# A change to a kernel

A Trainium2 kernel in raw Bass. Each change is traced through the code before it is run; then its result is given, and at the end why.

## The inputs

From the reference program:

~~~python
D_MODEL = 1024
BATCH = 1
SEQ = 256
DEPTH = 2
HG_HEADS = 4
HG_DK = 128
HG_DV = 128
HG_WIDTH = HG_HEADS * HG_DV
HG_CHUNK = 64
DA_HEADS = 4
DA_HEAD_DIM = 64
DA_V_DIM = 2 * DA_HEAD_DIM
DA_WIDTH = DA_HEADS * DA_V_DIM
Q_BLOCK = 128
D_FF = 2816
N_EXPERTS = 8
TOP_K = 2
D_FF_EXPERT = 3584
N_DENSE = (DEPTH + 1) // 2
N_MOE = DEPTH // 2
ADA_CHUNKS = 6
EPS = 1e-6
IN_SIZES = (HG_HEADS * HG_DK, HG_HEADS * HG_DK, HG_WIDTH, HG_WIDTH,
            DA_HEADS * 2 * DA_HEAD_DIM, DA_HEADS * 2 * DA_HEAD_DIM, DA_WIDTH,
            D_MODEL, D_MODEL)
D_IN = sum(IN_SIZES)
MLA_HEADS = 8
MLA_NOPE_DIM = 64
MLA_ROPE_DIM = 32
MLA_V_DIM = 64
MLA_Q_RANK = 384
MLA_KV_RANK = 256
MLA_QK_DIM = MLA_NOPE_DIM + MLA_ROPE_DIM
MOBA_HEADS = 8
MOBA_HEAD_DIM = 64
MOBA_WIDTH = MOBA_HEADS * MOBA_HEAD_DIM
MOBA_BLOCK = 256
MOBA_TOPK = 3
MOBA_Q_CHUNK = 16
CONV_CH = 512
CONV_WIDTH = 31
FFN_CONV_WIDTH = 3
ATTN_Q_BLOCK = 128
ROPE_THETA = 10000.0
NORM_EPS = 1e-6
N_BRANCH = 3
def setup_inputs(seed=0):
    out = dict(first_inputs(seed))
    for name, value in second_inputs(seed + 1).items():
        if name != "x":
            out[name + "_2"] = value
    return out
def setup_inputs(seed=0):
    import zlib
    import numpy as np
    out = dict(_drawn_inputs(seed))
    spreads = {}
    factors = {'hgrn_norm_g': 4.047,
     'da_qnorm_g': 4.707,
     'da_knorm_g': 4.013,
     'da_subln_g': 4.055,
     'b_mod_2': 3.053,
     'mix_norm_g_2': 6.86,
     'mla_q_norm_g_2': 8.0,
     'mla_kv_norm_g_2': 8.0,
     'mla_qn_nope_g_2': 8.0,
     'mla_qn_rope_g_2': 8.0,
     'mla_kn_nope_g_2': 8.0,
     'mla_kn_rope_g_2': 8.0,
     'moba_qn_g_2': 8.0,
     'moba_kn_g_2': 8.0,
     'conv_dw_b_2': 8.0,
     'conv_ln_g_2': 8.0,
     'conv_ln_b_2': 8.0,
     'b_conv_pw2_2': 8.0,
     'ffn_norm_g_2': 3.091,
     'ffn_dw_b_2': 7.153}
    for name, (base, spread) in spreads.items():
        noise = np.random.default_rng([zlib.crc32(name.encode()), seed]).standard_normal(out[name].shape)
        drawn = base * np.exp(spread * noise) if base else spread * noise
        out[name] = __import__('jax').numpy.asarray(drawn.astype(out[name].dtype))
    for name, factor in factors.items():
        out[name] = (out[name] * factor).astype(out[name].dtype)
    return out
~~~

## The kernel

This version passes the check below. Parts that the changes do not touch are left out, as marked.

~~~python
from contextlib import ExitStack
import math
import numpy as np
import concourse.bass as bass
from concourse import mybir
ALU = mybir.AluOpType
ACT = mybir.ActivationFunctionType
F32 = mybir.dt.float32
I32 = mybir.dt.int32
AX = mybir.AxisListType
P = 128
T = 256
D = 1024
DK = D // P
# ... lines 15 to 23 left out
RING = 4
# ... lines 25 to 32 left out
    at, n = {}, 0
    def put(name, width):
        nonlocal n
        at[name] = (n, width)
# ... lines 37 to 51 left out
    at, n = {}, 0
    def put(name, width):
        nonlocal n
        at[name] = (n, width)
# ... lines 56 to 62 left out
    at, n = constant_map()
# ... lines 64 to 92 left out
def make_plan():
    plan, state = [], {"chunk": 0, "bank": 0, "side": 0, "ada": 0, "fence": 0}
    def chunk(name, idx, width):
        c = dict(id=(name,) + tuple(idx), n=state["chunk"], slot=state["chunk"] % RING, name=name, idx=idx, width=width)
        state["chunk"] += 1
        return c
    def unit(parts, rhs, evac, load, free, mode="F", tile=0, ready=(), after=()):
        u = dict(kind="unit", g=state["bank"], bank=state["bank"] % GBANKS, parts=parts, rhs=rhs, evac=evac,
                 load=load, free=free, mode=mode, tile=tile, ready=ready, after=after)
# ... lines 102 to 107 left out
    def fence():
        state["fence"] += 1
        return dict(kind="fence", n=state["fence"])
    def adas(layer, lo, hi):
        out = []
        for a in range(lo, hi):
            out.append(dict(kind="ada", n=state["ada"], layer=layer, a=a))
            state["ada"] += 1
        return out
    def f_units(name, idx, kt, cols, rhs, evacs, ready=()):
        c = chunk(name, idx, kt * cols)
        n = len(evacs)
        return [unit([(c, kt, cols, 256 * j, 0)], rhs, evacs[j], [c] if j == 0 else [], [c] if j == n - 1 else [],
                     ready=ready) for j in range(n)]
# ... lines 122 to 124 left out
    def merge(units, sides, lead=0, every=1):
        out, i, n = [], 0, -1
        for u in units:
            out.append(u)
            n += u["kind"] == "unit"
            if u["kind"] == "unit" and n >= lead and (n - lead) % every == 0 and i < len(sides):
                out.append(sides[i])
                i += 1
        return out + sides[i:]
    def spread(items, extra):
        out, i, n = [], 0, 0
        units = sum(it["kind"] == "unit" for it in items)
        for it in items:
            out.append(it)
            if it["kind"] == "unit":
                n += 1
                while i * units < n * len(extra):
                    out.append(extra[i])
                    i += 1
        return out
    def norm(src, nt, gain, dst, inv, total=False, mat="ones", const=1.0, post=None, needs=()):
        return side("norm", src=src, nt=nt, gain=gain, dst=dst, inv=inv, total=total, mat=mat, const=const,
                    post=post, needs=list(needs))
    def modulate(layer, pre, gname, shift, scale):
        return side("modcols", gain=f"{pre}_{gname}", shift=shift, scale=scale, layer=layer), \
            norm("x", 8, "A", "h", 1.0 / D, total=True, post=("shift", layer, shift))
# ... lines 151 to 162 left out
    def evac(kind, *args):
        return (kind,) + args
    def glu_units(name, pre, nu, evacs):
        out = []
        for i in range(nu):
            c = chunk(name, pre + (i,), SLOT)
            ea, eb = evacs(i)
            out.append(unit([(c, DK, 512, 0, 0)], "h", ea, [c], []))
            out.append(unit([(c, DK, 512, 256, 0)], "h", eb, [], [c]))
        return out
    def down_units(name, pre, kt, rhs, evacs):
        out, half, ready = [], kt // 2, [("evac", state["bank"] - 1)]
        for i in range(4):
            cs = [chunk(name, pre + (i, k), half * 256) for k in range(2)]
            out.append(unit([(cs[0], half, 256, 0, 0), (cs[1], half, 256, 0, half)], rhs, evacs(i), cs, cs,
                            ready=ready))
        return out
    plan.append(side("start", needs=[]))
    for i in range(4):
        plan.append(dict(kind="first_mod", i=i, load=[chunk("first_mods", (i,), SLOT)]))
    for l in range(2):
# ... lines 184 to 186 left out
        plan.append(fence())
        w = "w_in1"
        z = f_units(w, (l, 1), DK, 512, "h", [evac("act", "Copy", "z", u) for u in range(2)])
        q = f_units(w, (l, 0), DK, 512, "h", [evac("act", "Copy", "q", u) for u in range(2)])
        cv = chunk(w, (l, 2), SLOT)
        v = t_units(cv, DK, 512, 0, "h", [evac("act", "Copy", "v", u) for u in range(2)], [cv])
        hg = f_units(w, (l, 3), DK, 512, "h", [evac("act", "Silu", "hg", u) for u in range(2)])
        dq = f_units(w, (l, 4), DK, 512, "h", [evac("act", "Copy", "dq", u) for u in range(2)])
        dk = f_units(w, (l, 5), DK, 512, "h", [evac("act", "Copy", "dk", u) for u in range(2)])
        cd = chunk(w, (l, 6), SLOT)
        dv = t_units(cd, DK, 512, 0, "h", [evac("act", "Copy", "dv", u) for u in range(2)], [cd])
        gates = []
        for i in range(4):
            gates += f_units(w, (l, 7 + i), DK, 512, "h",
                             [evac("act", "Sigmoid", "ga" if i < 2 else "gb", 2 * (i % 2) + u) for u in range(2)])
        sides = [side("hg_prep", layer=l, needs=[("evac", z[1]["g"])])]
        sides += [side("hg_level", level=n, needs=[("evac", q[1]["g"])] if n == 0 else [])
                  for n in (0,) + LEVELS + (128,)]
        sides += [side("hg_out", needs=[("evac", v[1]["g"])])]
        sides += [norm("z", 4, f"{pre}_hg_g", "z", 1.0 / 128, post=("mul", "hg"), needs=[("evac", hg[1]["g"])])]
        pa = f_units("w_pa", (l,), 4, 1024, "z", [evac("gate", "ga", u, 0) for u in range(4)],
                     ready=[("side_done", sides[-1]["s"])])
        pa[0]["after"] = [("evac", gates[-1]["g"])]
        sides += [norm("dq", 4, f"{pre}_qn_g", "dq", 1.0 / 64, mat="blk64", needs=[("evac", dk[1]["g"])])]
        sides += [norm("dk", 4, f"{pre}_kn_g", "dk", 1.0 / 64, mat="blk64"), side("lam", layer=l, needs=[])]
        sides += with_needs(attention("diff", "dv"), [("evac", dv[1]["g"])])
        sides += [norm("dq", 4, f"{pre}_sub_g", "dq", 1.0 / 128, const=1.0 - LAM_INIT[l])]
        items = merge(z + q + v + hg + dq + dk + dv + gates + pa, sides, lead=2)
        plan.extend(spread(items, rest))
        plan.append(fence())
        items = f_units("w_pb", (l,), 4, 1024, "dq", [evac("gate", "gb", u, 1) for u in range(4)])
        plan.extend(items)
        plan.append(fence())
        for i in range(2):
            plan.extend(f_units("w_o1", (l, i), DK, 512, "h", [evac("resid", l, 16, 2 * i + u) for u in range(2)]))
        plan.append(fence())
        plan.extend(modulate(l, pre, "ffn_g", 24, 32))
        if l == 0:
            plan.append(fence())
            items = glu_units("f13", (), FF_U, lambda i: (evac("glu_a", i), evac("glu_b", i)))
            plan.extend(spread(items, adas(1, 5, 20)))
            plan.append(fence())
            plan.extend(spread(down_units("f2", (), 22, "hid", lambda i: evac("resid", l, 40, i)),
                               adas(1, 20, 24)))
            plan.append(fence())
        else:
            plan.append(side("router", needs=[]))
            plan.append(fence())
            plan.append(dict(kind="experts"))
            plan.append(fence())
    for l in range(2):
        pre, L = f"b{l}", 2 + l
        plan.extend(modulate(L, pre, "mix_g", 0, 8))
        if l == 0:
            plan.append(side("rope_tables", needs=[]))
        plan.append(fence())
        w = "w_in2"
        lat = f_units(w, (l, 0), DK, 512, "h", [evac("act", "Copy", "lat", u) for u in range(2)])
        lat += f_units("w_in2x", (l,), DK, 256, "h", [evac("act", "Copy", "lat", 2)])
        mq = f_units(w, (l, 1), DK, 512, "h", [evac("act", "Copy", "mq", u) for u in range(2)])
        mk = f_units(w, (l, 2), DK, 512, "h", [evac("act", "Copy", "mk", u) for u in range(2)])
        cv = chunk(w, (l, 3), SLOT)
# ... lines 249 to 259 stand in the diff
        uq = f_units("w_uq", (l,), 3, 768, "ql",
                     [evac("act", "Copy", "qn", 0), evac("act", "Copy", "qn", 1), evac("act", "Copy", "qp", 0)],
                     ready=ready)
        ck = chunk("w_ukv", (l,), 2 * 1024)
        kn = [unit([(ck, 2, 1024, 256 * j, 0)], "kl", evac("act", "Copy", "kn", j), [ck] if j == 0 else [], [],
                   ready=ready) for j in range(2)]
        va = t_units(ck, 2, 1024, 512, "kl", [evac("act", "Copy", "va", u) for u in range(2)], [], ready=ready)
        sides = lat_norms
        sides += [norm("kr", 1, f"{pre}_kr_g", "kr", 1.0 / 32, mat="blk32", post=("rope", "32"))]
        sides += [norm("mq", 4, f"{pre}_bq_g", "mq", 1.0 / 64, mat="blk64", post=("rope", "64"),
# ... lines 270 to 276 stand in the diff
        sides += [norm("kn", 4, f"{pre}_kn_g", "kn", 1.0 / 64, mat="blk64")]
        sides += [norm("qp", 2, f"{pre}_qr_g", "qp", 1.0 / 32, mat="blk32", post=("rope", "32"))]
        mla = attention_steps()
        sides += [attention_step("mla", "va", mla, n) for n in range(8)]
        sides += [side("center", layer=l, needs=[])]
        sides += [norm("ca", 4, f"{pre}_ln_g", "ca", 1.0 / 512, total=True, post=("silu", f"{pre}_ln_b"))]
        conv_over = sides[-1]["s"]
        sides += [attention_step("mla", "va", mla, n) for n in range(8, 10)]
        outs = f_units("w_moba", (l,), 4, 1024, "mq", [evac("gate", "g1", u, 0) for u in range(4)],
                       ready=[("side_done", moba_over)])
# ... lines 287 to 293 stand in the diff
            items = spread(items[:ahead], adas(2, 20, 24) + adas(3, 0, 4)) + items[ahead:]
        plan.extend(items)
        plan.append(fence())
        plan.extend(f_units("w_mla", (l,), 4, 1024, "qn", [evac("gate", "g0", u, 1) for u in range(4)]))
        plan.append(fence())
        for i in range(2):
            plan.extend(f_units("w_o2", (l, i), DK, 512, "h", [evac("resid", L, 16, 2 * i + u) for u in range(2)]))
        plan.append(fence())
        plan.extend(modulate(L, pre, "ffn_g", 24, 32))
        plan.append(fence())
        items = glu_units("up", (l,), FF_U, lambda i: (evac("fir_a", l, i), evac("fir_b", l, i)))
        if l == 0:
            items = spread(items, adas(3, 4, 19))
        plan.extend(items)
        plan.append(fence())
        items = down_units("down", (l,), 22, "hid", lambda i: evac("resid", L, 40, i))
        if l == 0:
            items = spread(items, adas(3, 19, 24))
        plan.extend(items)
        plan.append(fence())
    plan.append(dict(kind="end"))
    return plan
def tensor_order(steps):
    out, held = [], []
    def let(all_of_them):
        while held:
            out.append(held.pop(0))
            if not all_of_them and out[-1][1] == "sums":
                return
    for it in steps:
        if it["kind"] == "unit":
            for key in it["ready"]:
                if key[0] == "side_done" and any(h["s"] <= key[1] for h, _ in held):
                    let(True)
            out.append((it, None))
            let(False)
        elif it["kind"] in SIDES:
            if it["kind"] == "norm" and it["post"] and it["post"][0] == "rope":
                held.append((it, "sums"))
                held.append((it, "turned"))
            else:
                held.append((it, None))
        elif it["kind"] in ("ada", "first_mod", "conv"):
            out.append((it, None))
        else:
            let(True)
            out.append((it, None))
    let(True)
    return out
class Book:
    def __init__(self):
        self.known, self.whole = {}, {}
        self.restart()
    def restart(self):
        self.at, self.count = {}, {}
class Count:
    def __init__(self, name, book):
        self.name, self.book = name, book
# ... lines 352 to 359 left out
        self.book.at[key] = (name, self.book.count.get(name, 0))
    def at(self, *key):
        return self.book.known[key][1] if key in self.book.known else 0
# ... lines 363 to 371 left out
    def at(self, *key, last_round=False):
        name, count = self.book.known.get(key, (self.name, 1))
        per = self.book.whole.get(name, 1)
        if last_round or name.startswith("round_slot"):
            return self.n * per + count
        return self.n * per + count + per
    def now(self):
        return self.n * self.share() + self.share() + self.book.count.get(self.name, 0)
def build(nc, arrays, out, book, ccols, ccons):
# ... lines 381 to 383 left out
    with ExitStack() as ctx:
        def sb(name, shape, dt=F32):
            return ctx.enter_context(nc.sbuf_tensor(name, shape, dt))
        xT = sb("xT", [P, 8, T])
        hT = sb("hT", [P, 8, T])
        ring = sb("ring", [P, RING, SLOT])
# ... lines 390 to 401 left out
        def region(off, nt, w=T):
            return work[:, off:off + nt * w].rearrange("p (a b) -> p a b", b=w)
        R = {"x": xT[:, :, :], "h": hT[:, :, :]}
        off = 0
        for name, nt in (("q", 4), ("z", 4), ("hg", 4), ("dq", 4), ("dk", 4), ("ga", 8), ("gb", 8)):
            R[name] = region(off, nt)
            off += nt * T
# ... lines 409 to 419 left out
        R["lat"] = region(off, 6)
        R["ql"], R["kl"], R["kr"] = region(off, 3), region(off + 3 * T, 2), region(off + 5 * T, 1)
        R["ca"] = region(off, 4)
        off += 6 * T
        for name, nt in (("mq", 4), ("mk", 4), ("gates", 24), ("qn", 4), ("kn", 4), ("qp", 2)):
            R[name] = region(off, nt)
            off += nt * T
        R["g0"], R["g1"], R["g2"] = R["gates"][:, 0:8, :], R["gates"][:, 8:16, :], R["gates"][:, 16:24, :]
        for name in ("mv", "va"):
# ... lines 429 to 444 left out
        picked = region(off, DK, P)
# ... lines 446 to 456 left out
        now4 = small[:, 144:148]
        passes = sb("passes", [P, 1], I32)
        R["fir"] = region(44 * T, 8)
        assert 52 * T <= temp2 - 1024
        R["conv_gate"] = R["gates"][:, 22:24, :]
        def temps(s_item):
            base = temp2 if s_item.get("block2") else hb
            sq = region(base, 8)
            return sq, region(base + 2048, 4), region(base + 3072, 4), region(base, 4)
        def soft(s_item):
            base = (temp2 + 4096) if s_item.get("block2") else hb + 4096
            return (work[:, base:base + 512].rearrange("p (c n) -> p c n", c=2),
                    work[:, base + 512:base + 1024].rearrange("p (c n) -> p c n", c=2),
                    work[:, base + 1024:base + 1536])
        block2 = False
        for it in plan:
            if it["kind"] == "rope_tables":
                block2 = True
            it["block2"] = block2
        def col(name, i=0, n=1):
            o, w = colat[name]
            assert i + n <= w
            return cols[:, o + i:o + i + n]
        def con(name, i=0, n=None):
            o, w = conat[name]
            return cons[:, o + i:o + (i + n if n else w)]
        def gbank(b):
            return psum[:, b, :].rearrange("p (a t) -> p a t", t=T)
        def sbank(i):
            return psum[:, GBANKS + i, :]
        ada_bank = psum[:, 7, :]
        def sem(name):
            return ctx.enter_context(nc.semaphore(name))
        tensor_done, scalar_done = sem("tensor_done"), sem("scalar_done")
        vector_done, gpsimd_done = sem("vector_done"), sem("gpsimd_done")
        columns_loaded, inputs_loaded, stored = sem("columns_loaded"), sem("inputs_loaded"), sem("stored")
        slot_loaded = [sem(f"slot{i}_loaded") for i in range(RING)]
        mod_loaded = [sem(f"mod{i}_loaded") for i in range(2)]
        done = {"PE": tensor_done, "ACT": scalar_done, "DVE": vector_done, "POOL": gpsimd_done}
        book.restart()
        vector_pass = sem("vector_pass")
        tensor_round, scalar_round, vector_round = sem("tensor_round"), sem("scalar_round"), sem("vector_round")
        rounds = {"round_PE": tensor_round, "round_ACT": scalar_round, "round_DVE": vector_round}
        round_loaded = [sem(f"round_slot{i}_loaded") for i in range(RING)]
        cut = [i for i, it in enumerate(plan) if it["kind"] == "experts"]
        before, after = (plan[:cut[0]], plan[cut[0] + 1:]) if cut else (plan, [])
        block = ctx.enter_context(nc.Block())
        @block.sync
        def _(sp):
            w = Count("SP", book)
            used, fences = {}, []
            sp.dma_start(cols[:, :], ccols).then_inc(columns_loaded, w.step(("columns",), of="columns", by=16))
            def first_loads():
                sp.dma_start(xT[:, :, :], arrays["xT"]).then_inc(inputs_loaded, w.step(of="inputs", by=16))
                sp.dma_start(cons[:, :], ccons).then_inc(inputs_loaded, w.step(of="inputs", by=16))
                sp.dma_start(pos[:, :], arrays["positions"].to_broadcast([P, T])).then_inc(
                    inputs_loaded, w.step(("inputs",), of="inputs", by=16))
            def run(steps):
# ... lines 515 to 522 stand in the diff
                            sp.wait_ge(tensor_done, w.at("used", last["n"]))
                        used[c["slot"]] = c
                        src = arrays[c["name"]]
                        for i in c["idx"]:
# ... lines 527 to 532 stand in the diff
                    sp.wait_ge(tensor_done, w.at("used", c["n"]))
                sp.wait_ge(vector_done, w.at("passes"))
                n_passes = sp.value_load(passes[0:1, 0:1], min_val=1, max_val=2)
                with sp.Fori(0, n_passes) as p:
                    with sp.Fori(0, EXPERTS) as e:
                        r = Rounds("SP", book, p * EXPERTS + e)
                        for c in range(EXPERT_CHUNKS):
                            slot = c % RING
                            src = arrays["m13"][e, c] if c < FE_U else arrays["m2"][e, (c - FE_U) // 4, (c - FE_U) % 4]
                            n = SLOT if c < FE_U else 7 * 512
                            if c >= RING:
                                sp.wait_ge(tensor_round, r.at("r_used", c - RING))
                            else:
                                last = EXPERT_CHUNKS - 1 - (EXPERT_CHUNKS - 1 - c) % RING
                                sp.wait_ge(tensor_round, r.at("r_used", last, last_round=True))
                            sp.dma_start(ring[:, slot, 0:n], src).then_inc(
                                round_loaded[slot], r.step(("r_loaded", c), of=f"round_slot{slot}", by=16))
                sp.wait_ge(tensor_done, w.at("experts_over", "PE"))
                used.clear()
            run(after)
            sp.wait_ge(vector_done, w.at("fence", fences[-1], "DVE"))
            sp.dma_start(out, xT[:, :, :]).then_inc(stored, 16)
            sp.wait_ge(stored, 16)
        @block.tensor
        def _(pe):
            w = Count("PE", book)
            def begin(it):
                if it["s"]:
                    pe.wait_ge(tensor_done, w.at("side", it["s"] - 1, "PE"))
                    pe.wait_ge(scalar_done, w.at("side", it["s"] - 1, "ACT"))
                    pe.wait_ge(vector_done, w.at("side", it["s"] - 1, "DVE"))
                for key in it["needs"]:
                    pe.wait_ge(done[w.by(*key)], w.at(*key))
            def fence(it):
                w.mark("fence", it["n"], "PE")
                pe.wait_ge(scalar_done, w.at("fence", it["n"], "ACT"))
                pe.wait_ge(vector_done, w.at("fence", it["n"], "DVE"))
            mm, ev = nc.tensor.matmul, {}
            def unit(it):
                g = it["g"]
                prev = ev.get(it["bank"])
                if prev is not None:
                    pe.wait_ge(done[w.by("evac", prev)], w.at("evac", prev))
                ev[it["bank"]] = g
                for key in it["ready"]:
                    if key[0] == "side_done":
                        pe.wait_ge(vector_done, w.at("side", key[1], "DVE"))
                    else:
                        pe.wait_ge(done[w.by(*key)], w.at(*key))
                rhs = R[it["rhs"]]
                total = sum(p[1] for p in it["parts"])
                n = 0
                if it["mode"] == "F":
                    for j in range(2):
                        n = 0
                        for c, kt, width, col0, k0 in it["parts"]:
                            pe.wait_ge(slot_loaded[c["slot"]], w.at("loaded", c["n"]))
                            wt = ring[:, c["slot"], 0:kt * width].rearrange("p (k n) -> p k n", n=width)
                            for k in range(kt):
                                last = mm(gbank(it["bank"])[:, j, :], wt[:, k, col0 + j * P:col0 + (j + 1) * P],
                                          rhs[:, k0 + k, :], start=(n == 0), stop=(n == total - 1))
# ... lines 594 to 602 left out
            def ada_step(it):
# ... lines 604 to 606 left out
                if n == 0:
                    pe.wait_ge(inputs_loaded, w.at("inputs"))
# ... lines 609 to 612 left out
            def first_mod(it):
# ... lines 614 to 617 left out
                for j in range(4):
                    for k in range(DK):
                        last = mm(ada_bank[:, 4 * it["i"] + j:4 * it["i"] + j + 1], wt[:, k, j * P:(j + 1) * P],
                                  act_c[:, 0, k:k + 1], start=(k == 0), stop=(k == DK - 1))
                last.then_inc(tensor_done, w.step(("first_mod", it["i"]), ("used", c["n"])))
            def norm(it, part):
                nt = it["nt"]
                if part == "turned":
                    pe.wait_ge(vector_done, w.at("scaled", it["s"]))
                    for t in range(nt):
# ... lines 628 to 634 left out
                for t in range(nt):
                    if it["total"]:
                        last = mm(sbank(0)[:, 0:T], con(it["mat"], 0, P), sq[:, t, :], start=(t == 0), stop=(t == nt - 1))
# ... lines 638 to 665 left out
            def attn(it):
# ... lines 667 to 684 left out
                if it["load"]:
                    i, q = it["load"]
                    n = (q + 1) * P
                    for c in range(2):
                        o = sbank(c)[:, 0:n]
                        rows = slice(c * 64, c * 64 + 64)
                        Q, K = {"diff": ("dq", "dk"), "moba": ("mq", "mk"), "mla": ("qn", "kn")}[what]
# ... lines 692 to 701 left out
            def expert(r, e):
# ... lines 703 to 732 left out
                for i in range(FE_U):
                    o = bank(2 + i)
                    pe.wait_ge(round_loaded[i % RING], r.at("r_loaded", i))
                    wt = ring[:, i % RING, :].rearrange("p (k n) -> p k n", n=512)
                    for k in range(DK):
                        last = mm(o, picked[:, k, :], wt[:, k, :], start=(k == 0), stop=(k == DK - 1))
# ... lines 739 to 742 left out
                for half in range(2):
                    o = bank(2 + FE_U + half)
                    for kg in range(4):
                        c = FE_U + 4 * half + kg
                        pe.wait_ge(round_loaded[c % RING], r.at("r_loaded", c))
                        wt = ring[:, c % RING, 0:7 * 512].rearrange("p (k n) -> p k n", n=512)
# ... lines 749 to 764 left out
            def run(steps):
                for it, part in tensor_order(steps):
# ... lines 767 to 771 left out
                    elif kind == "first_mod":
                        first_mod(it)
                    elif kind == "fence":
                        fence(it)
                    elif kind in ("conv", "end"):
                        pass
                    else:
# ... lines 779 to 790 left out
                        elif kind == "center":
                            begin(it)
                            pe.wait_ge(gpsimd_done, w.at("conv_out", it["layer"]))
                            for t in range(4):
                                last = mm(sbank(0)[:, 0:T], con("ones", 0, P), R["ca"][:, t, :], start=(t == 0), stop=(t == 3))
                            last.then_inc(tensor_done, w.step(("center", it["s"])))
                        elif kind == "router":
                            begin(it)
                            for t in range(2):
                                for k in range(DK):
                                    last = mm(sbank(0)[:, t * 8:t * 8 + 8], R["h"][:, k, t * P:(t + 1) * P],
                                              col("router", 8 * k, 8), start=(k == 0), stop=(k == DK - 1))
# ... lines 803 to 824 left out
            if after:
# ... lines 826 to 831 left out
                pe.drain().then_inc(tensor_done, w.step(("experts_over", "PE")))
            run(after)
        @block.scalar
        def _(act):
            w = Count("ACT", book)
            def begin(it):
                if it["s"]:
                    act.wait_ge(scalar_done, w.at("side", it["s"] - 1, "ACT"))
                    act.wait_ge(tensor_done, w.at("side", it["s"] - 1, "PE"))
                    act.wait_ge(vector_done, w.at("side", it["s"] - 1, "DVE"))
                for key in it["needs"]:
                    act.wait_ge(done[w.by(*key)], w.at(*key))
            def fence(it):
                w.mark("fence", it["n"], "ACT")
                act.wait_ge(tensor_done, w.at("fence", it["n"], "PE"))
                act.wait_ge(vector_done, w.at("fence", it["n"], "DVE"))
            A = nc.scalar.activation
            def unit(it):
                e, g = it["evac"], it["g"]
                if e[0] == "act":
                    act.wait_ge(tensor_done, w.at("unit", g))
                    for key in it["after"]:
                        act.wait_ge(vector_done, w.at(*key))
                    if it["mode"] == "F":
                        dst, src = R[e[2]][:, 2 * e[3]:2 * e[3] + 2, :], gbank(it["bank"])
                    else:
                        dst, src = R[e[2]][:, e[3], :], psum[:, it["bank"], :]
                    A(dst, src, {"Copy": ACT.Copy, "Silu": ACT.Silu, "Sigmoid": ACT.Sigmoid}[e[1]]).then_inc(scalar_done, w.step(("evac", g)))
                elif e[0] == "conv_in":
                    act.wait_ge(tensor_done, w.at("unit", g))
                    u = e[2]
                    if e[1] == "Copy":
                        A(R["cu"][:, 2 * u:2 * u + 2, CONV_W - 1:PADT], gbank(it["bank"]), ACT.Copy).then_inc(scalar_done, w.step(("evac", g)))
                    else:
                        act.wait_ge(vector_done, w.at("conv_gate_used", it["g"] - 1))
                        A(R["conv_gate"], gbank(it["bank"]), ACT.Sigmoid).then_inc(scalar_done, w.step(("evac", g)))
                elif e[0] == "glu_a":
                    act.wait_ge(tensor_done, w.at("unit", g))
                    if e[1] >= 2:
                        act.wait_ge(vector_done, w.at("evac", g - 3))
                    A(R["silu"][:, 2 * (e[1] % 2):2 * (e[1] % 2) + 2, :], gbank(it["bank"]), ACT.Silu).then_inc(scalar_done, w.step(("glu_a", g)))
                    w.mark("evac", g)
                elif e[0] in ("fir_a", "fir_b"):
                    act.wait_ge(tensor_done, w.at("unit", g))
                    l, i = e[1], e[2]
                    act.wait_ge(vector_done, w.at("fir_used", g - 2))
                    b = 4 * (i % 2) + (2 if e[0] == "fir_b" else 0)
                    for j in range(2):
                        tile = (0 if e[0] == "fir_a" else 22) + 2 * i + j
                        A(R["fir"][:, b + j, :], gbank(it["bank"])[:, j, :], ACT.Identity,
                                 bias=col(f"b{l}_fb", tile), scale=col(f"b{l}_fw", 2 * 44 + tile)).then_inc(scalar_done, w.step(("fir_0", g)))
                    if e[0] == "fir_b":
                        a = 4 * (i % 2)
                        act.wait_ge(vector_done, w.at("fir_sum", g - 1))
                        act.wait_ge(scalar_done, w.now())
                        A(R["fir"][:, a:a + 2, :], R["fir"][:, a:a + 2, :], ACT.Silu).then_inc(scalar_done, w.step(("fir_silu", g)))
            def norm(it):
                begin(it)
                sq, t1, y, _ = temps(it)
                nt = it["nt"]
                src = R[it["src"]]
                n = T if it["total"] else nt * T
                A(sq[:, 0:nt, :], src[:, 0:nt, :], ACT.Square).then_inc(scalar_done, w.step(("squares", it["s"])))
                act.wait_ge(vector_done, w.at("mean", it["s"]))
                nn = 1 if it["total"] else nt
                A(y[:, 0:nn, :], t1[:, 0:nn, :], ACT.Ln).then_inc(scalar_done, w.step())
                act.wait_ge(scalar_done, w.now())
                A(y[:, 0:nn, :], y[:, 0:nn, :], ACT.Exp, scale=-0.5).then_inc(scalar_done, w.step(("root", it["s"])))
                post = it["post"]
                if post and post[0] == "shift":
                    for t in range(nt):
                        act.wait_ge(vector_done, w.at("scaled_tile", it["s"], t))
                        A(R["h"][:, t, :], R["h"][:, t, :], ACT.Identity,
                                 bias=ada[:, post[1] % 2, post[2] + t:post[2] + t + 1]).then_inc(scalar_done, w.step())
                if post and post[0] == "silu":
                    for t in range(nt):
                        act.wait_ge(vector_done, w.at("scaled_tile", it["s"], t))
                        A(R[it["dst"]][:, t, :], R[it["dst"]][:, t, :], ACT.Silu, bias=col(post[1], t)).then_inc(scalar_done, w.step())
            def hg_prep(it):
                begin(it)
                A(R["kin"], R["z"], ACT.Sigmoid, scale=-1.0).then_inc(scalar_done, w.step(("kin", it["s"])))
                if it["layer"] == 0:
                    act.wait_ge(vector_done, w.at("abs_z", it["s"]))
                    A(R["e"], R["e"], ACT.Exp, scale=-1.0).then_inc(scalar_done, w.step())
                    act.wait_ge(scalar_done, w.now())
                    A(R["e"], R["e"], ACT.Ln, bias=1.0).then_inc(scalar_done, w.step(("softplus", it["s"])))
                else:
                    A(R["e"], R["z"], ACT.Sigmoid).then_inc(scalar_done, w.step())
                    act.wait_ge(vector_done, w.at("lb_in", it["s"]))
                    A(small[:, 8:12], small[:, 8:12], ACT.Sigmoid).then_inc(scalar_done, w.step(("lb", it["s"])))
                    act.wait_ge(vector_done, w.at("forget", it["s"]))
                    A(R["qt"], R["e"], ACT.Ln).then_inc(scalar_done, w.step(("log_f", it["s"])))
            def attn(it):
                begin(it)
                soft_s, soft_w, turned = soft(it)
                what = it["what"]
                if it["turn"]:
                    i, q = it["turn"]
                    act.wait_ge(tensor_done, w.at("attn_turn", it["s"]))
                    act.wait_ge(tensor_done, w.at("attn_out", it["s"]))
                    for c in range(1 if what == "diff" else 2):
                        n = (q + 1) * P
                        last = A(turned[:, c * 256:c * 256 + n], sbank(2)[:, c * 256:c * 256 + n], ACT.Copy)
                        last.then_inc(scalar_done, w.step())
                if it["load"]:
                    i, q = it["load"]
                    n = (q + 1) * P
                    act.wait_ge(vector_done, w.at("neg_max", it["s"]))
                    for c in range(2):
                        A(soft_s[:, c, 0:n], soft_s[:, c, 0:n], ACT.Exp, bias=small[:, 22 + c:23 + c],
                                 accum_out=small[:, 24 + c:25 + c]).then_inc(scalar_done, w.step(("exps", it["s"])))
            def expert(r, e):
                for half in range(2):
                    act.wait_ge(tensor_round, r.at("r_bank", half))
                    act.wait_ge(tensor_round, r.at("r_used", FE_U - 1, last_round=True))
                    A(picked[:, 4 * half:4 * half + 4, :], psum[:, half, :].rearrange("p (f n) -> p f n", n=P),
                      ACT.Copy).then_inc(scalar_round, r.step(("r_evac", half), ("r_picked",)))
                def turned(i):
                    act.wait_ge(tensor_round, r.at("r_turn", i))
                    if i == 0:
                        act.wait_ge(tensor_round, r.at("r_used", EXPERT_CHUNKS - 1, last_round=True))
                    A(hid_e[:, 2 * i:2 * i + 2, :], sbank(i % 2)[:, 0:T].rearrange("p (j n) -> p j n", n=P),
                      ACT.Copy).then_inc(scalar_round, r.step(("r_turned", i)))
# ... lines 955 to 968 left out
            def run(steps):
                for it in steps:
# ... lines 971 to 975 left out
                    elif kind in ("ada", "first_mod", "conv", "end"):
# ... lines 977 to 1016 left out
            if after:
# ... lines 1018 to 1024 left out
            run(after)
        @block.vector
        def _(dve):
# ... lines 1028 to 1042 left out
            def unit(it):
# ... lines 1044 to 1047 left out
                if kind == "conv_in":
                    if e[1] == "Sigmoid":
# ... lines 1050 to 1052 left out
                        V.tensor_tensor(cu, cu, R["conv_gate"], ALU.mult).then_inc(vector_done, w.step(("conv_gate_used", g)))
# ... lines 1054 to 1079 left out
                for key in it["after"]:
# ... lines 1081 to 1087 left out
                elif kind == "gate":
                    _, name, u, add = e
                    y, gate = R["h"][:, 2 * u:2 * u + 2, :], R[name][:, 2 * u:2 * u + 2, :]
                    if not add:
                        V.tensor_tensor(y, ps, gate, ALU.mult).then_inc(vector_done, w.step(("evac", g)))
                    else:
                        V.tensor_tensor(gate, ps, gate, ALU.mult).then_inc(vector_done, w.step(("evac", g)))
                        dve.wait_ge(vector_done, w.now())
                        V.tensor_tensor(y, y, gate, ALU.add).then_inc(vector_done, w.step())
                elif kind == "gate_bias":
                    _, name, u, bias = e
                    y, gate = R["h"][:, 2 * u:2 * u + 2, :], R[name][:, 2 * u:2 * u + 2, :]
                    for j in range(2):
                        V.scalar_tensor_tensor(out=gate[:, j, :], in0=ps[:, j, :], scalar=col(bias, 2 * u + j),
                                                  in1=gate[:, j, :], op0=ALU.add, op1=ALU.mult).then_inc(vector_done, w.step(("evac", g)))
                    dve.wait_ge(vector_done, w.now())
                    V.tensor_tensor(y, y, gate, ALU.add).then_inc(vector_done, w.step())
                elif kind == "resid":
                    _, layer, at, u = e
                    for j in range(2):
                        x = R["x"][:, 2 * u + j, :]
                        V.scalar_tensor_tensor(out=x, in0=ps[:, j, :],
                                                  scalar=ada[:, layer % 2, at + 2 * u + j:at + 2 * u + j + 1], in1=x,
                                                  op0=ALU.mult, op1=ALU.add).then_inc(vector_done, w.step(("evac", g)))
            def norm(it):
                begin(it)
                sq, t1, y, u = temps(it)
                nt, s = it["nt"], it["s"]
                dve.wait_ge(tensor_done, w.at("sums", s))
                nn = 1 if it["total"] else nt
# ... lines 1118 to 1133 left out
                for t in range(nt):
# ... lines 1135 to 1138 left out
                    V.scalar_tensor_tensor(out=dst[:, t, :], in0=src[:, t, :], scalar=gcol,
                                              in1=y[:, 0 if it["total"] else t, :], op0=ALU.mult, op1=ALU.mult).then_inc(vector_done, w.step(("scaled_tile", s, t), ("scaled", s)))
                post = it["post"]
                if post and post[0] == "mul":
                    dve.wait_ge(vector_done, w.now())
                    V.tensor_tensor(dst[:, 0:nt, :], dst[:, 0:nt, :], R[post[1]][:, 0:nt, :], ALU.mult).then_inc(vector_done, w.step())
                if post and post[0] == "rope":
                    dve.wait_ge(vector_done, w.now())
                    d = dst[:, 0:nt, :]
                    cos = R["cos" + post[1]].to_broadcast([P, nt, T]) if nt > 1 else R["cos" + post[1]]
                    sin = R["sin" + post[1]].to_broadcast([P, nt, T]) if nt > 1 else R["sin" + post[1]]
                    dve.wait_ge(tensor_done, w.at("turned", s))
                    V.tensor_tensor(d, d, cos, ALU.mult).then_inc(vector_done, w.step())
                    for b in range((nt + 1) // 2):
                        m = min(2, nt - 2 * b)
                        V.tensor_tensor(t1[:, 2 * b:2 * b + m, :],
                                           sbank(2 + b)[:, 0:m * T].rearrange("p (a t) -> p a t", t=T),
                                           sin[:, 2 * b:2 * b + m, :] if nt > 1 else sin, ALU.mult).then_inc(vector_done, w.step())
                    dve.wait_ge(vector_done, w.now())
                    V.tensor_tensor(d, d, t1[:, 0:nt, :], ALU.add).then_inc(vector_done, w.step())
            def hg_prep(it):
                begin(it)
                s, z, e, qt = it["s"], R["z"], R["e"], R["qt"]
                if it["layer"] == 0:
# ... lines 1163 to 1207 left out
            def attn(it):
# ... lines 1209 to 1211 left out
                if it["out"]:
                    i, q = it["out"]
                    dve.wait_ge(tensor_done, w.at("attn_out", s))
                    dst = R[{"diff": "dq", "moba": "mq", "mla": "qn"}[what]][:, i, q * P:(q + 1) * P]
# ... lines 1216 to 1271 left out
                    V.tensor_tensor(eq[:, t], eq[:, t], con("before").rearrange("p (e j) -> p e j", e=8), ALU.mult).then_inc(vector_done, w.step())
# ... lines 1273 to 1313 left out
            def rope_tables(it):
# ... lines 1315 to 1318 left out
                dve.wait_ge(inputs_loaded, w.at("inputs"))
# ... lines 1320 to 1370 left out
            def run(steps):
                for it in steps:
# ... lines 1373 to 1377 left out
                    elif kind in ("conv", "end"):
                        pass
                    elif kind == "first_mod":
                        if it["i"] == 3:
                            dve.wait_ge(columns_loaded, w.at("columns"))
                            dve.wait_ge(tensor_done, w.at("first_mod", 3))
                            V.tensor_tensor(ada[:, 0, 0:16], ada_bank[:, 0:16], col("a0_mod_b", 0, 16),
                                            ALU.add).then_inc(vector_done, w.step(("ada", -1)))
                    elif kind == "ada":
                        n = it["n"]
                        dve.wait_ge(tensor_done, w.at("ada_sum", n))
                        pre = ("a0", "a1", "b0", "b1")[it["layer"]]
                        V.tensor_tensor(ada[:, it["layer"] % 2, 2 * it["a"]:2 * it["a"] + 2], ada_bank[:, 0:2],
                                           col(pre + "_mod_b", 2 * it["a"], 2), ALU.add).then_inc(vector_done, w.step(("ada", n)))
                    else:
                        if kind == "norm":
                            norm(it)
                        elif kind == "modcols":
                            begin(it)
                            dve.wait_ge(vector_done, w.now())
                            sc = ada[:, it["layer"] % 2, it["scale"]:it["scale"] + 8]
# ... lines 1399 to 1407 left out
                        elif kind == "lam":
                            begin(it)
                            l, s = it["layer"], it["s"]
# ... lines 1411 to 1417 left out
                        elif kind == "center":
# ... lines 1419 to 1423 left out
                            V.tensor_tensor(R["ca"], R["ca"], mu.to_broadcast([P, 4, T]), ALU.subtract).then_inc(vector_done, w.step())
# ... lines 1425 to 1431 left out
            if after:
# ... lines 1433 to 1445 left out
            run(after)
        @block.gpsimd
        def _(pool):
# ... lines 1449 to 1451 left out
            def load(k):
                if k < len(steps):
                    it = steps[k]
                    pool.wait_ge(gpsimd_done, w.now())
                    pool.dma_start(mod_in[:, k % 2, :], arrays["mods"][it["layer"], it["a"]]).then_inc(
                        mod_loaded[k % 2], w.step(("mod_in", k), of=f"mod{k % 2}", by=16))
            def ada_products(it):
                k = it["n"]
                buf = mod_in[:, k % 2, :]
                b3 = buf.rearrange("p (k n) -> p k n", k=DK)
                cvec = act_c[:, it["layer"] // 2, :].unsqueeze(2).to_broadcast([P, DK, 256])
# ... lines 1463 to 1473 left out
            def conv(it):
                l = it["layer"]
                pool.wait_ge(vector_done, w.at("conv_gate_used", it["gate"]))
                pool.wait_ge(tensor_done, w.at("unit", it["va"]))
                y, part = R["ca"], mod_in[:, 0, 0:4 * T].rearrange("p (a t) -> p a t", t=T)
# ... lines 1479 to 1488 left out
            for it in plan:
                seen += it["kind"] == "ada"
                if it["kind"] == "conv":
                    after_conv.update({seen: it["layer"], seen + 1: it["layer"]})
# ... lines 1493 to 1495 left out
            for it in plan:
                if it["kind"] == "ada":
                    ada_products(it)
                elif it["kind"] == "conv":
                    conv(it)
                    for k, layer in after_conv.items():
                        if layer == it["layer"]:
                            load(k)
def lay_out(i):
# ... lines 1505 to 1533 left out
    lat = np.concatenate([w[:, :, :640], np.tile(w[:, :, 640:672], (1, 1, 4))], 2)
    main = np.concatenate([lat[:, :, :512], w[:, :, 672:]], 2)
    a["w_in2"] = np.stack([tiles(x, 512) for x in main])
    a["w_in2x"] = np.stack([tiles(np.ascontiguousarray(x[:, 512:]), 256)[0] for x in lat])
    uq = i["w_uq_2"].reshape(2, 384, 8, 96)
    a["w_uq"] = np.stack([tiles(np.concatenate([u[:, :, :64].reshape(384, 512), u[:, :, 64:].reshape(384, 256)], 1), 768)[0]
                          for u in uq])
# ... lines 1541 to 1549 left out
    at, n = column_map()
# ... lines 1551 to 1584 left out
    put("router", i["moe_router"][0].reshape(DK, P, 8).transpose(1, 0, 2).reshape(P, 64))
# ... lines 1586 to 1594 left out
def kernel(**inputs):
    import concourse.bacc as bacc
    from concourse.bass_utils import run_bass_kernel_spmd
    arrays = lay_out({k: np.asarray(v) for k, v in inputs.items()})
# ... lines 1599 to 1606 left out
~~~

## The check

Each version is built for the chip and then run in the instruction-level simulator with its race detector on. The run must end, and the outputs must be finite and agree with the reference within bounds. A version can fail by a data race, a semaphore race, a deadlock, NaN or inf, wrong values, a read of memory that it has not written, or a refusal by the build. The simulator fills memory that was never written with NaN and refuses most reads of bytes that still belong to an earlier tile. The race detector takes semaphore waits and drains, with what follows from them, as order. Queue order serves between TensorE's matmuls and transposes, except in the row-tile case below; on another engine it does not order a compute instruction's write after an earlier compute instruction's read, whatever the distance. It also counts as data races, when nothing orders them, two engines on one PSUM bank and 32-partition quadrant, reads included; two matmuls from different row tiles of one tiling mode into one bank and quadrant; and two Pool instructions in which different Q7 cores both read or both write the same 16 partitions, the cores being counted from each operand's start partition. A wait on an engine's compute instruction covers its earlier compute instructions. Most reads of SBUF or PSUM bytes last written under another tensor's name are refused, padding included.

## Change 1, to the kernel above

~~~diff
--- before.py
+++ after.py
@@ -249,11 +249,6 @@
         mv = t_units(cv, DK, 512, 0, "h", [evac("act", "Copy", "mv", u) for u in range(2)], [cv])
         ca = f_units(w, (l, 4), DK, 512, "h", [evac("conv_in", "Copy", u) for u in range(2)])
         cg = f_units(w, (l, 5), DK, 512, "h", [evac("conv_in", "Sigmoid", u) for u in range(2)])
-        gates = []
-        for i in range(6):
-            gates += f_units(w, (l, 6 + i), DK, 512, "h",
-                             [evac("act", "Sigmoid", "gates", 2 * i + u) for u in range(2)])
-        gates[-1]["after"] = [("conv_gate_used", cg[1]["g"])]
         lat_norms = [norm("ql", 3, f"{pre}_ql_g", "ql", 1.0 / 384, total=True, needs=[("evac", lat[2]["g"])]),
                      norm("kl", 2, f"{pre}_kl_g", "kl", 1.0 / 256, total=True)]
         ready = [("side_done", s["s"]) for s in lat_norms]
@@ -270,7 +265,12 @@
                        needs=[("evac", mk[1]["g"])]),
                   norm("mk", 4, f"{pre}_bk_g", "mk", 1.0 / 64, mat="blk64", post=("rope", "64"))]
         moba = with_needs(attention("moba", "mv"), [("evac", mv[1]["g"])])
-        cg.append(dict(kind="conv", layer=l, gate=cg[1]["g"], va=va[1]["g"]))
+        gates = []
+        for i in range(6):
+            gates += f_units(w, (l, 6 + i), DK, 512, "h",
+                             [evac("act", "Sigmoid", "gates", 2 * i + u) for u in range(2)])
+        gates[-1]["after"] = [("conv_gate_used", cg[1]["g"])]
+        va.append(dict(kind="conv", layer=l, gate=cg[1]["g"], va=va[1]["g"]))
         sides += moba
         moba_over = sides[-1]["s"]
         sides += [norm("qn", 4, f"{pre}_qn_g", "qn", 1.0 / 64, mat="blk64", needs=[("evac", va[1]["g"])])]
@@ -287,7 +287,7 @@
         outs[0]["after"] = [("evac", gates[-1]["g"])]
         outs += f_units("w_pw", (l,), 4, 1024, "ca", [evac("gate_bias", "g2", u, f"{pre}_pw_b") for u in range(4)],
                         ready=[("side_done", conv_over)])
-        units = lat + mq + mk + mv + uq + kn + va + ca + cg + gates + outs
+        units = lat + mq + mk + mv + ca + cg + uq + kn + va + gates + outs
         items = units[:3] + [sides[0], sides[1]] + merge(units[3:], sides[2:], lead=4)
         if l == 0:
             ahead = [it["kind"] for it in items].index("conv")
@@ -515,8 +515,6 @@
                 for it in steps:
                     if it["kind"] == "fence":
                         fences.append(it["n"])
-                    if it["kind"] == "first_mod" and it["i"] == RING - 1:
-                        first_loads()
                     for c in it["load"] if it["kind"] in ("unit", "first_mod") else ():
                         last = used.get(c["slot"])
                         if last is not None:
@@ -527,6 +525,8 @@
                             src = src[i]
                         sp.dma_start(ring[:, c["slot"], 0:c["width"]], src).then_inc(
                             slot_loaded[c["slot"]], w.step(("loaded", c["n"]), of=f"slot{c['slot']}", by=16))
+                    if it["kind"] == "first_mod" and it["i"] == RING - 1:
+                        first_loads()
             run(before)
             if after:
                 for c in used.values():
~~~

### Trace

1. The hunks in order.
   - Hunk 1 removes the creation of the six `gates` chunks (12 units) from after `cg`.
   - Hunk 2 creates them after `va`, so chunk numbers, ring slots and unit numbers `g` change. The `conv` item is hung on `va` instead of `cg`.
   - Hunk 3 reorders the plan: `ca + cg` move ahead of `uq + kn + va`. This touches `cu`, `conv_gate`, the gbanks and `ca`/`ql`/`kl`.
   - Hunks 4 and 5 move `first_loads()` from before the fourth `first_mod` load to after it (`inputs_loaded`, slot 3).

2. Names. `va[1]["g"]` is read when the `conv` dict is made, and `va` then holds two units. The append makes `conv` element 2, so the later `needs=[("evac", va[1]["g"])]` still names a unit. `gates` exists before `outs[0]["after"]`. No `side(...)` call moved, so `s` keeps plan order.

3. Slots. Chunks are numbered at creation, and creation order is now plan order: lat, mq, mk, mv, ca, cg, uq, kn/va, gates, outs. SP follows `used[c["slot"]]` in plan order and waits `("used", last["n"])`. PE consumes in the same order, so every awaited use precedes its waiter. `ck` is loaded at `kn[0]` and shared with `va`, with no other slot reuse skipping that wait.

4. Side positions. `units[3:]` is numbered n=0: mq 0–1, mk 2–3, mv 4–5, ca 6–7, cg 8–9, uq 10–12, kn 13–14, va 15–16, gates 17–28, outs 29–36. With `lead=4`: kr after 4, mq norm after 5, mk norm after 6, moba from 7. The `attention` body is left out; the MLA split `range(8)` plus `range(8, 10)` gives ten steps, and ten for moba fill 7–16. Could the `qn` norm wait on an evacuation that lies later on ACT? It lands after n=17, and `va[1]` is n=16, so its evacuation comes first, by one place.

5. PE order and banks, with g relative to lat: mv 7–8, ca 9–10, cg 11–12, uq 13–15. `GBANKS` is left out, but the `ev` map waits on the bank's last issued user whatever the modulus; three is consistent with four sbanks and bank 7. `tensor_order` gives: mv1, kr sums; ca0, kr turned, mq sums; ca1, mq turned, mk sums; cg0, mk turned, moba0; cg1, moba1; uq0.
   - cg0 needs the evacuation of 8, which ACT does before the mq norm.
   - cg1 needs 9, which ACT does after the mq norm; that norm's sums precede cg1.
   - uq0 needs 10, evacuated after the mk norm, whose sums precede cg0.

6. Does the new place of `cg` make an ACT–DVE cycle? ACT: ca1, moba0, cg0, moba1, cg1. DVE: moba0, cg0 multiply, moba1, cg1 multiply. ACT's cg1 waits `("conv_gate_used", it["g"] - 1)`, which is cg0's multiply, needing only ACT's cg0. ACT's moba1 needs PE's moba1, after unit cg1, whose bank is free by step 5. For cg0, g−1 is ca1, an unknown key, so the count is 0. No cycle.

7. `conv` writes `R["ca"]`, tiles 0–3 of the lat region, over `ql` (0–2) and the first `kl` tile. It waits `w.at("unit", it["va"])`, and `va` is the last reader of `kl`, after `uq` and `kn` on PE, whose matmuls complete in program order per the Trainium skill's TensorE page. Its `cu` reads wait for cg1's multiply. The hazard closes.

8. Earlier writes to `cu` and `conv_gate`. The offset of `cu` is left out. In the old order `cu` was already live beside the later moba steps and the qn/kn/qp norms, which share `temps` and `soft` offsets with the earlier sides. `conv_gate` is gates tiles 22–23; of the gate units only unit 11 writes there, and its `after` still carries `conv_gate_used` of cg1. Regions of earlier phases lie behind a fence.

9. Ada interleave. Twenty units still precede `conv`, so `spread` places all eight adas before it and `after_conv` sees the same count. Pool's order of products, then conv, is unchanged.

10. Input loads. `first_mod` i=0..3 use slots 0–3 with no previous user, so SP does not wait between them. `first_loads()` follows at the item level. The three increments still total 48 under `("inputs",)`, and PE's and DVE's printed waits are for that total, not for queue order. A later issue only delays them.

11. Weighing. The riskiest new access is `conv` writing `ca` over `ql`/`kl`, closed by `pool.wait_ge(tensor_done, w.at("unit", it["va"]))`. The tightest order is the `qn` norm, one unit after `va[1]`, and it holds. Forecast: a pass, with residual doubt in the omitted layout and attention lines.

Verdict before the run: it passes the check (chance of passing: 91 in 100).

### Result

The version failed with a data race.

~~~text
RaceCondition: Single-core race (core 0)
READ(xT) without proper synchronization with prior op WRITE(xT) that updates inputs_loaded to 16, but this READ only waited on inputs_loaded >= 0. The prior op is SDMA packets on HWDGE queue of SP (qSPDynamicHW) engines 0,1,2,3,4,5,6,7,8,9,10,11,12,13,14,15 (#5 on engine 0).
Prior Instruction I-57 :  SP DMACopy out=[dt.float32@xT_set:[[2048, 128], [1, 2048]]] in=[dt.float32@in_xT_set:[[2048, 128], [1, 2048]]] queue=qSPDynamicHW mode=Copy oob_is_err=True cce_op=AluOpType.bypass single_packet=False ant_dge_precooked=True  update:S[inputs_loaded]+=16
Current Instruction I-7168 : ACT Activation wait:S[vector_done]>=2 out=[dt.float32@work_set+11264:[[22144, 128], [1, 2048]]] in=[dt.float32@xT_set:[[2048, 128], [1, 2048]], 0, 1, 0] func=ActivationFunctionType.Square  update:S[scalar_done]++1
~~~

## Trying a fix

The message sets ACT's `Square` of the first `norm("x", ...)`, reading `xT`, against the DMA that raises `inputs_loaded` to 16. ACT waits `vector_done>=2` and nothing on `inputs_loaded`. Before the change, `xT` was issued ahead of slot 3's fourth load on the same queue. That load's increments land after each engine's earlier writes; PE's `first_mod` 3 waits for it, and DVE waits for PE, so ACT was likely covered by that chain. Moving `first_loads()` behind the load removes this cover. The repair can supply a wait for all three input loads, 3 × 16 = 48, under `("inputs",)`. Before `Square` is the right place: it also covers this norm's PE read of `cons` and DVE read of `xT`, likely ordered through the squares and sums. `rope_tables` and ada 0 already wait.

~~~diff
--- before.py
+++ after.py
@@ -892,4 +892,6 @@
                 src = R[it["src"]]
                 n = T if it["total"] else nt * T
+                if it["src"] == "x":
+                    act.wait_ge(inputs_loaded, w.at("inputs"))
                 A(sq[:, 0:nt, :], src[:, 0:nt, :], ACT.Square).then_inc(scalar_done, w.step(("squares", it["s"])))
                 act.wait_ge(vector_done, w.at("mean", it["s"]))
~~~

ACT now reads `xT` only after the full 48, and the later readers in that norm follow its semaphores. SP issues the three input loads without waiting for a compute engine, since slots 0 to 3 have no earlier user, so no cycle arises; no count or space changes. The residual risk is an omitted early reader of `cons`, or an overlap of the earlier `cu` writes that this first race hid. A pass is likely. Chance of passing: 85 in 100.

The patched version passed the check.

The pass confirms that the missing wait was the fault and that the moved units, run along with it, raise none in this check; the patched version was not run on a chip. It cures the race and keeps the whole change. Later `x` norms repeat a wait already met, which adds no order. "slot 3's fourth load" is inexact: it is the fourth `first_mod` load and slot 3's first. That PE and DVE are covered rests partly on left-out lines.

## Why change 1 failed

The rule that decides the case is on the Trainium skill's DMA page: an engine's semaphore increment lands only after that engine's earlier writes. So, for two loads on one hardware queue with no wait between them, the later load's full count vouches for the earlier load only if the later one ran on every engine that the earlier one used, and a count never vouches for a load issued after it. The old order had the protective direction; the moved hunk reversed it. PE's own wait for slot 3's load is in left-out lines of `first_mod`, so that link of the old chain is inferred; the missing wait on `inputs_loaded` is what the message reports.

A chip could be harmed too: nothing orders the 1 MiB load before the read, so stale data is possible (not run).

The trace in hindsight. Step 10 went wrong: "PE's and DVE's printed waits are for that total, not for queue order. A later issue only delays them." It examined the readers that wait on `inputs_loaded` and never listed the readers of xT that do not. The printed ACT `norm` has no such wait, and `modulate` makes `norm("x", 8, ...)` an early consumer; following that read back to slot 3's load would have shown the gap.

Step 11 inherited the error by calling the `ca` write the riskiest access. The counts in steps 4 and 9 (20 units before `conv`, eight adas) hold on recount. The failing run stopped at the input loads and said nothing of steps 5 to 7; the patched version's pass agrees with their ordering conclusions.

To carry over. When a DMA is moved behind another on the same queue, list every reader of its destination and check which had been ordered only through the other DMA's semaphore; readers that wait on its own semaphore say nothing about the rest.
